# Modulated transformer block: FFN, gated linear attention, softmax attention, merge, FFN

A Trainium2 kernel in raw Bass, and a series of changes to it. Each change is traced through the code, then its result is given.

`build` writes one instruction stream per engine inside a `Block`, and the streams are ordered by counting semaphores whose thresholds carry running bases such as `c0` and `u0`. Modulation weights pass through `mod_pe`, `mod_copy` and `mod_finish` in three groups of six blocks, which fill `modv`, `coef` and `gates`. Each `Norm` squares chunks on the Activation engine into the two slots of `sq`, sums them with a matmul into `ps[c]`, takes the root into `rstd`, and inverts it on the Vector engine; one without `final` then scales into the two slots of `norm_t` and forms high and low parts. Matmuls in the FFNs and projections use weight panels that the Vector engine splits into `wh` and `wl`. Between the two FFNs stand gated linear attention, softmax attention and a merge, and a final norm follows the second.

## The inputs

The reference program's inputs, by name, type and shape:

~~~text
x: float32 [1, 1024, 1024]
c: float32 [1, 1024]
ctx: float32 [1, 256, 1024]
c_ctx: float32 [1024]
w_mod: float32 [1, 1024, 9216]
b_mod: float32 [1, 9216]
g_norm: float32 [1, 3, 1024]
w_ffn_up: float32 [1, 2, 1024, 5632]
w_ffn_down: float32 [1, 2, 2816, 1024]
w_in: float32 [1, 1024, 4384]
g_q: float32 [1, 64]
g_k: float32 [1, 64]
w_decay: float32 [1, 2, 16, 256]
b_decay: float32 [1, 2, 256]
g_gla: float32 [1, 128]
w_branch: float32 [1, 2, 512, 1024]
b_gate: float32 [1, 2048]
w_out: float32 [1, 1024, 1024]
g_final: float32 [1024]
~~~

## The kernel

This version passes the check below. Parts that the changes do not touch are left out, as marked.

~~~python
from contextlib import ExitStack
import concourse.bass as bass
from concourse import mybir
import numpy as np
F32 = mybir.dt.float32
F32R = mybir.dt.float32r
I32 = mybir.dt.int32
ALU = mybir.AluOpType
ACT = mybir.ActivationFunctionType
AX_X = mybir.AxisListType.X
P = 128
D = 1024
KT = D // P
SEQ = 1024
CTX = 256
TOK = SEQ + CTX
D_FF = 2816
EPS = 1e-6
HEADS, KV_HEADS, HD = 8, 2, 64
GLA_HEADS, DK, DV = 4, 64, 128
RANK = 16
GATE_NORM = 16.0
GRID_W = 64
ROPE_THETA = 10000.0
SCALE = HD ** -0.5
LAT = [(0, 512), (512, 512)]
ALL = LAT + [(1024, 256)]
C_Q, C_K, C_V = 0, 512, 640
C_GQ, C_GK, C_GV, C_GZ, C_LOW, C_GATE = 768, 1024, 1280, 1792, 2304, 2336
A_BMOD, A_GNORM, A_GFINAL, A_BGATE, A_C = 0, 72, 96, 104, 120
B_CCTX, B_BDEC, B_GGLA, B_GQ, B_GK = 0, 8, 12, 13, 14
B_ROWS = 15
N_LEVELS = 7
K_ID, K_ONES, K_BLK, K_PERM, K_MASK = 0, 1, 2, 3, 4
N_CONST = K_MASK + N_LEVELS
PANEL0 = 2
CHUNK = 128
N_CHUNKS = TOK // CHUNK
LAT_CHUNKS = SEQ // CHUNK
# ... lines 40 to 62 left out
def build(nc, x, c, ctx_in, c_ctx, w_mod, b_mod, g_norm, w_ffn_up, w_ffn_down, w_in, g_q, g_k,
# ... lines 64 to 66 left out
    def at(name, kb, shape, dt=F32):
        return nc.alloc_sbuf_tensor_at(name, [P, *shape], dt, offset=base + int(kb * 1024))
    def sem(name):
        return stack.enter_context(nc.semaphore(name))
# ... lines 71 to 100 left out
    psum = stack.enter_context(nc.psum_tensor("psum", [P, 8 * 512], F32))
# ... lines 102 to 120 left out
    def split_panel(dve, p, n=1024):
        q, par = p
        dve.wait_ge(raw_loaded[par], 16 * q)
        dve.wait_ge(panel_used, 2 * q + par - 1)
        nc.vector.tensor_copy(wh[:, par, 0:n], raw[:, par, 0:n]).then_inc(panel_split, 1)
        dve.wait_ge(panel_split, 4 * q + 2 * par + 1)
        nc.vector.tensor_tensor(wl[:, par, 0:n], raw[:, par, 0:n], wh[:, par, 0:n].bitcast(F32),
                                ALU.subtract).then_inc(panel_split, 1)
    def pn(p):
        return (p // 2, p % 2)
# ... lines 131 to 141 left out
    MOD_BLOCKS = 9 * D // 512
    MOD_GROUP = MOD_BLOCKS // 3
    MOD_LATE = 4 * MOD_GROUP
# ... lines 145 to 174 left out
    N_VEC_DMA = 12
    def load_pe(pe):
        pe.wait_ge(const_loaded, 16)
        pe.wait_ge(vec_loaded, 16 * N_VEC_DMA)
        pe.transpose(ps[7][:, 0:P], vec_a[:, :], ident).then_inc(cols_ready, 1)
        pe.transpose(ps[7][:, P:P + B_ROWS], vec_b[0:B_ROWS, :], ident[0:B_ROWS, 0:B_ROWS]).then_inc(cols_ready, 1)
        for i in range(TOK // P):
            pe.wait_ge(rows_loaded[i], 16)
            for q in range(2):
                u = 2 * i + q
                if u >= 6:
                    pe.wait_ge(turn_evac_s if q else turn_evac_v, (u - 6) // 2 + 1)
                for k in range(4):
                    mm = pe.transpose(ps[u % 6][:, k * P:(k + 1) * P],
                                      x_rows[:, i, (4 * q + k) * P:(4 * q + k + 1) * P], ident)
                mm.then_inc(turned, 1)
        pe.wait_ge(silu_c_done, 2)
        pe.wait_ge(cols_copied, 3)
        pe.wait_ge(turn_evac_v, 10)
        pe.wait_ge(turn_evac_s, 10)
    def mod_pe(pe, blocks, to_turn):
        def turn(n):
            pe.wait_ge(mod_copied, n + 1)
            for q in range(4):
                m = 4 * (n % MOD_GROUP) + q
                mm = pe.transpose(ps[3 + n // MOD_GROUP][:, 2 * m:2 * m + 2],
                                  mod_row[0:2, n % 2, q * P:(q + 1) * P], ident[0:2, 0:2])
            mm.then_inc(mod_turned, 1)
        for n in blocks:
            if n >= 2:
                pe.wait_ge(mod_copied, n - 1)
            for half in range(2):
                p = 2 * n + half
                pe.wait_ge(mod_loaded[p % 3], 16 * (p // 3 + 1))
                for k in range(4):
                    mm = pe.matmul(ps[6 + n % 2][0:2, :], silu_c[:, 4 * half + k, :], mod_slot(p)[:, k, :],
                                   start=(p % 2 == 0 and k == 0), stop=(p % 2 == 1 and k == 3))
                mm.then_inc(mod_product, 1)
            if n - 2 in to_turn:
                turn(n - 2)
        for n in blocks[-2:]:
            if n in to_turn:
                turn(n)
    def mod_copy(dve, n):
        dve.wait_ge(mod_product, 2 * (n + 1))
        if n >= 2:
            dve.wait_ge(mod_turned, n - 1)
        nc.vector.tensor_copy(mod_row[0:2, n % 2, :], ps[6 + n % 2][0:2, :]).then_inc(mod_copied, 1)
    def mod_finish(dve, i):
        dve.wait_ge(mod_turned, MOD_GROUP * (i + 1))
        nc.vector.tensor_tensor(modv[:, 24 * i:24 * i + 24, :],
                                ps[3 + i][:, 0:48].rearrange("p (n s) -> p n s", s=2),
                                cols_a[:, A_BMOD + 24 * i:A_BMOD + 24 * i + 24].unsqueeze(2)
                                .to_broadcast([P, 24, 2]), ALU.add).then_inc(mod_evac, 1)
        dve.wait_ge(mod_evac, i + 1)
        nc.vector.scalar_tensor_tensor(
            coef[:, i, :, :], modv[:, 8 * (3 * i + 1):8 * (3 * i + 2), :], 1.0,
            cols_a[:, A_GNORM + 8 * i:A_GNORM + 8 * i + 8].unsqueeze(2).to_broadcast([P, 8, 2]),
            ALU.add, ALU.mult).then_inc(coef_done, 1)
        nc.vector.tensor_scalar(gates[:, i, :, :], modv[:, 8 * (3 * i + 2):8 * (3 * i + 3), :],
                                1.0 if i == 1 else 0.5, None, ALU.mult).then_inc(coef_done, 1)
    def turn_evac(nc_copy, q, done):
        for i in range(TOK // P):
# ... lines 238 to 240 left out
    def load_act(act):
        act.wait_ge(cols_copied, 3)
        nc.scalar.activation(silu_c[:, :, 0], cols_a[:, A_C:A_C + 8], ACT.Silu).then_inc(silu_c_done, 1)
        nc.scalar.activation(silu_c[:, :, 1], cols_b[:, B_CCTX:B_CCTX + 8], ACT.Silu).then_inc(silu_c_done, 1)
        def copy(u, o, i):
            act.wait_ge(turned, u + 1)
            return nc.scalar.activation(o, i, ACT.Copy)
        turn_evac(copy, 1, turn_evac_s)
    def load_dve(dve):
        nc.vector.memset(eps, EPS).then_inc(cols_copied, 1)
        dve.wait_ge(cols_ready, 2)
        nc.vector.tensor_copy(cols_a[:, :], ps[7][:, 0:P]).then_inc(cols_copied, 1)
        nc.vector.tensor_copy(cols_b[:, 0:B_ROWS], ps[7][:, P:P + B_ROWS]).then_inc(cols_copied, 1)
        def copy(u, o, i):
            dve.wait_ge(turned, u + 1)
            return nc.vector.tensor_copy(o, i)
        turn_evac(copy, 0, turn_evac_v)
        dve.wait_ge(cols_copied, 3)
    class Norm:
        sq_done, sq_used = sem("sq_done"), sem("sq_used")
        root_done, rstd_done = sem("root_done"), sem("rstd_done")
        scaled, hi_done, lo_done = sem("scaled"), sem("hi_done"), sem("lo_done")
        def __init__(self, c0, i, h, hi, lo, chunks, final=None):
            self.i, self.h, self.hi, self.lo, self.chunks, self.final = i, h, hi, lo, chunks, final
            self.c0, self.u0 = c0, KT * c0
        def normed(self, eng, c):
            eng.wait_ge(self.lo_done, self.u0 + KT * (c + 1))
        def act(self, act, ready):
            def squares(c):
                t0, w = self.chunks[c]
                for k in range(KT):
                    u = c * KT + k
                    ready(act, c, k)
                    if u >= 2:
                        act.wait_ge(self.sq_used, self.u0 + u - 1)
                    nc.scalar.activation(sq[:, u % 2, 0:w], self.h[:, k, t0:t0 + w], ACT.Square)\
                        .then_inc(self.sq_done, 1)
            squares(0)
            for c, (t0, w) in enumerate(self.chunks):
                if c + 1 < len(self.chunks):
                    squares(c + 1)
                act.wait_ge(self.sq_used, self.u0 + KT * (c + 1))
                nc.scalar.activation(rstd[:, t0:t0 + w], ps[c][:, 0:w], ACT.Sqrt, bias=eps, scale=1.0 / D)\
                    .then_inc(self.root_done, 1)
                if self.final is not None:
                    continue
                s = 1 if t0 >= SEQ else 0
                for k in range(KT):
                    u = c * KT + k
                    act.wait_ge(self.scaled, self.u0 + u + 1)
                    nc.scalar.activation(self.hi[:, k, t0:t0 + w], norm_t[:, u % 2, 0:w], ACT.Identity,
                                         bias=modv[:, 8 * 3 * self.i + k, s:s + 1]).then_inc(self.hi_done, 1)
        def pe(self, pe, before=lambda c: None):
            for c, (t0, w) in enumerate(self.chunks):
                before(c)
                for k in range(KT):
                    u = c * KT + k
                    pe.wait_ge(self.sq_done, self.u0 + u + 1)
                    pe.matmul(ps[c][:, 0:w], ones, sq[:, u % 2, 0:w], start=(k == 0), stop=(k == KT - 1))\
                        .then_inc(self.sq_used, 1)
        def dve(self, dve, after=lambda u: None):
            n = len(self.chunks)
            def lo(u):
                c, k = divmod(u, KT)
                t0, w = self.chunks[c]
                s = 1 if t0 >= SEQ else 0
                dve.wait_ge(self.hi_done, self.u0 + u + 1)
                nc.vector.scalar_tensor_tensor(self.lo[:, k, t0:t0 + w], norm_t[:, u % 2, 0:w],
                                               modv[:, 8 * 3 * self.i + k, s:s + 1],
                                               self.hi[:, k, t0:t0 + w].bitcast(F32), ALU.add, ALU.subtract)\
                    .then_inc(self.lo_done, 1)
            for c, (t0, w) in enumerate(self.chunks):
                dve.wait_ge(self.root_done, self.c0 + c + 1)
                nc.vector.reciprocal(rstd[:, t0:t0 + w], rstd[:, t0:t0 + w]).then_inc(self.rstd_done, 1)
                dve.wait_ge(self.rstd_done, self.c0 + c + 1)
                for k in range(KT):
                    u = c * KT + k
                    if self.final is not None:
                        nc.vector.scalar_tensor_tensor(self.final[:, k, t0:t0 + w], self.h[:, k, t0:t0 + w],
                                                       cols_a[:, A_GFINAL + k:A_GFINAL + k + 1],
                                                       rstd[:, t0:t0 + w], ALU.mult, ALU.mult)\
                            .then_inc(self.scaled, 1)
                        continue
                    s = 1 if t0 >= SEQ else 0
                    if u >= 2:
                        dve.wait_ge(self.lo_done, self.u0 + u - 1)
                    nc.vector.scalar_tensor_tensor(norm_t[:, u % 2, 0:w], self.h[:, k, t0:t0 + w],
                                                   coef[:, self.i, k, s:s + 1], rstd[:, t0:t0 + w],
                                                   ALU.mult, ALU.mult).then_inc(self.scaled, 1)
                    if u >= 1:
                        lo(u - 1)
                    after(u)
            if self.final is None:
                lo(n * KT - 1)
    class Ffn:
        GROUPS = D_FF // 256
        def __init__(self, tag, f, gate_i, h, norm, hid_hi, hid_lo, chunks, panel0):
            self.f, self.gate_i, self.h, self.norm = f, gate_i, h, norm
            self.hh, self.hl, self.chunks, self.panel0 = hid_hi, hid_lo, chunks, panel0
            self.up_done = sem(f"up_done_{tag}")
            self.a_free = sem(f"a_free_{tag}")
            self.b_free = sem(f"b_free_{tag}")
            self.hid_done = sem(f"hid_done_{tag}")
            self.down_done = sem(f"down_done_{tag}")
            self.down_free = sem(f"down_free_{tag}")
            self.end_panel = panel0 + 6 * self.GROUPS
            self.down_banks = (6, 7, 5) if len(chunks) == 3 else (6, 7, 2, 5)
            self.n_down = len(self.down_banks)
# ... lines 349 to 368 left out
        def pe(self, pe):
            C = len(self.chunks)
            def body(g, last):
                for j in range(4):
                    t, half = j // 2, j % 2
                    wait_panel(pe, self.panel(g, j))
                    for c, (t0, w) in enumerate(self.chunks):
                        if j == 0:
                            self.norm.normed(pe, c)
                        pe.wait_ge(self.b_free if half else self.a_free, g * (2 * C) + (t * C + c + 1))
                        if j == 1 and c == 2:
                            pe.wait_ge(self.down_free, g * (8 * C) + self.n_down)
                        o = ps[c + 3 * half][:, 0:w]
                        for k in range(KT):
                            mm = three(pe, o, wh[:, self.slot(j), k * P:(k + 1) * P],
                                       wl[:, self.slot(j), k * P:(k + 1) * P],
                                       self.norm.hi[:, k, t0:t0 + w], self.norm.lo[:, k, t0:t0 + w],
                                       k == 0, k == KT - 1)
                        mm.then_inc(self.up_done if c < C - 1 else panel_used, 1)
                for j in range(4, 6):
                    wait_panel(pe, self.panel(g, j))
                    for n in range(4):
                        for c, (t0, w) in enumerate(self.chunks):
                            i = ((j - 4) * 4 + n) * C + c
                            if j == 4 and n == 0:
                                pe.wait_ge(self.hid_done, g * (4 * C) + 2 * (C + c) + 2)
                            pe.wait_ge(self.down_free, g * (8 * C) + (i + 1))
                            o = ps[self.down_banks[i % self.n_down]][:, 0:w]
                            for k in range(2):
                                cols = slice(k * 512 + n * P, k * 512 + (n + 1) * P)
                                mm = three(pe, o, wh[:, self.slot(j), cols], wl[:, self.slot(j), cols],
                                           self.hh[:, k, t0:t0 + w], self.hl[:, k, t0:t0 + w], k == 0, k == 1)
                            mm.then_inc(self.down_done if not (n == 3 and c == C - 1) else panel_used, 1)
            self.run(pe, body)
        def wait_up(self, eng, g, t, half, c):
            C = len(self.chunks)
# ... lines 405 to 408 left out
        def act(self, act):
            C = len(self.chunks)
            act.sem_inc(self.a_free, C)
            def body(g, last):
                for t in range(2):
                    for c, (t0, w) in enumerate(self.chunks):
                        self.wait_up(act, g, t, 0, c)
                        act.wait_ge(self.b_free, g * (2 * C) + (t * C + c + 1))
                        nc.scalar.activation(silu_a[:, c, 0:w], ps[c][:, 0:w], ACT.Silu).then_inc(self.a_free, 1)
            self.run(act, body)
        def dve(self, dve):
            C = len(self.chunks)
            dve.sem_inc(self.b_free, C)
            dve.sem_inc(self.down_free, self.n_down)
            def hidden(g, t):
                for c, (t0, w) in enumerate(self.chunks):
                    u = t * C + c
                    self.wait_up(dve, g, t, 1, c)
                    dve.wait_ge(self.a_free, g * (2 * C) + (u + C + 1))
                    nc.vector.tensor_tensor(prod[:, c % 2, 0:w], silu_a[:, c, 0:w], ps[3 + c][:, 0:w],
                                            ALU.mult).then_inc(self.b_free, 1)
                    dve.wait_ge(self.b_free, g * (2 * C) + (u + C + 1))
                    nc.vector.tensor_copy(self.hh[:, t, t0:t0 + w], prod[:, c % 2, 0:w]).then_inc(self.hid_done, 1)
                    dve.wait_ge(self.hid_done, g * (4 * C) + (2 * u + 1))
                    nc.vector.tensor_tensor(self.hl[:, t, t0:t0 + w], prod[:, c % 2, 0:w],
                                            self.hh[:, t, t0:t0 + w].bitcast(F32), ALU.subtract)\
                        .then_inc(self.hid_done, 1)
            def residual(g, j, ns):
                for n in ns:
                    for c, (t0, w) in enumerate(self.chunks):
                        i = ((j - 4) * 4 + n) * C + c
                        if n == 3 and c == C - 1:
                            dve.wait_ge(panel_used, g * 6 + (self.panel0 + j + 1))
                        else:
                            dve.wait_ge(self.down_done, g * (8 * C - 2) + (i - (j - 4) + 1))
                        s = 1 if t0 >= SEQ else 0
                        k = (j - 4) * 4 + n
                        hk = self.h[:, k, t0:t0 + w]
                        nc.vector.scalar_tensor_tensor(hk, ps[self.down_banks[i % self.n_down]][:, 0:w], gates[:, self.gate_i, k, s:s + 1],
                                                       hk, ALU.mult, ALU.add).then_inc(self.down_free, 1)
            def body(g, last):
                for j in range(6):
                    if j < 4:
                        split_panel(dve, self.panel(g, j + 1))
                    if j in (1, 3):
                        hidden(g, j // 2)
                    if j == 4:
                        dve.wait_ge(self.down_free, g * (8 * C) + self.n_down)
                    if j >= 4:
                        residual(g, j, (0,))
                        if not (last and j == 5):
                            split_panel(dve, self.panel(g, j + 1))
                        residual(g, j, (1, 2, 3))
            self.run(dve, body)
        def wait_end(self, eng):
            eng.wait_ge(self.down_free, self.n_down + 8 * len(self.chunks) * self.GROUPS)
    def result_pe(pe, ready):
        for i in range(SEQ // P):
            ready(pe, i)
# ... lines 468 to 535 left out
    h_dram = nc.dram_tensor("h_saved", (P, KT, SEQ), F32, kind="Internal").ap()
    gate_dram = nc.dram_tensor("gates_saved", (20, P, SEQ), F32, kind="Internal").ap()
# ... lines 538 to 543 left out
    N_KEPT = len(win)
# ... lines 545 to 559 left out
    def win_pe(pe, panel0, norm):
        u = 0
        for i, (_, m, chunks, _) in enumerate(win):
            p = panel0 + i
            wait_panel(pe, pn(p))
            for c, (t0, w) in enumerate(chunks):
                if i == 0:
                    norm.normed(pe, c)
                if u >= 8:
                    pe.wait_ge(win_evac, u - 7)
                for k in range(KT):
                    cols = slice(k * m, (k + 1) * m)
                    mm = three(pe, ps[u % 8][0:m, 0:w], wh[:, p % 2, cols], wl[:, p % 2, cols],
                               norm.hi[:, k, t0:t0 + w], norm.lo[:, k, t0:t0 + w], k == 0, k == KT - 1)
                mm.then_inc(win_done if c < len(chunks) - 1 else panel_used, 1)
                u += 1
    def win_act(act, panel0):
        act.wait_ge(h_saved, 16)
        inner, kept = 0, sum(len(ch) for _, _, ch, _ in win[:N_KEPT])
        for u, (i, c) in enumerate(win_units):
            _, m, chunks, target = win[i]
            t0, w = chunks[c]
            if c < len(chunks) - 1:
                inner += 1
                act.wait_ge(win_done, inner)
            else:
                act.wait_ge(panel_used, panel0 + i + 1)
            src = ps[u % 8][0:m, 0:w]
            if i < N_KEPT:
                nc.scalar.activation(target(t0, w), src, ACT.Copy).then_inc(win_evac, 1)
                continue
            n = u - kept
            if n >= 4:
                act.wait_ge(saved[n % 4], 16 * (n // 4))
            if target < 4:
                nc.scalar.activation(staged[:, n % 4, :], src, ACT.Silu).then_inc(win_evac, 1)
            else:
                b = A_BGATE + target - 4
                nc.scalar.activation(staged[:, n % 4, :], src, ACT.Sigmoid, bias=cols_a[:, b:b + 1])\
                    .then_inc(win_evac, 1)
            act.wait_ge(win_evac, u + 1)
            act.dma_start(gate_dram[target, :, t0:t0 + w], staged[:, n % 4, :]).then_inc(saved[n % 4], 16)
# ... lines 602 to 633 left out
    def gla_state_pe(pe, n_win_units):
# ... lines 635 to 642 left out
        for u, (j, c) in enumerate(dec_units):
# ... lines 644 to 646 left out
            pe.matmul(ps[u % 2][:, 0:w], wdec[0:2 * RANK, j * P:(j + 1) * P], low_f[0:2 * RANK, t0:t0 + w],
                      start=True, stop=True).then_inc(g_logit, 1)
        def turn_keys(s):
            d, ch, _, _ = steps[s]
# ... lines 651 to 672 left out
    def gla_state_act(act):
# ... lines 674 to 676 left out
        for u, (j, c) in enumerate(dec_units):
            t0, w = ALL[c]
            b = cols_b[:, B_BDEC + j:B_BDEC + j + 1]
            act.wait_ge(g_logit, u + 1)
            nc.scalar.activation(la[:, j, t0:t0 + w], ps[u % 2][:, 0:w], ACT.Abs, bias=b).then_inc(g_abs, 1)
        for j in range(4):
            act.wait_ge(g_abs, 3 * (j + 1))
            nc.scalar.activation(la[:, j, :], la[:, j, :], ACT.Exp, scale=-1.0).then_inc(g_exp, 1)
        for j in range(4):
            act.wait_ge(g_exp, j + 1)
            nc.scalar.activation(la[:, j, :], la[:, j, :], ACT.Ln, bias=1.0).then_inc(g_ln, 1)
        act.wait_ge(g_last, 4)
        nc.scalar.activation(elast[:, :, :], last[:, :, :], ACT.Exp, scale=1.0 / GATE_NORM).then_inc(g_elast, 1)
# ... lines 690 to 698 left out
    def gla_state_dve(dve):
        nc.vector.memset(wdec[0:2 * RANK, :], 0.0).then_inc(dec_zero, 1)
        for u, (j, c) in enumerate(dec_units):
# ... lines 702 to 704 left out
            nc.vector.tensor_scalar(cum[:, j, t0:t0 + w], ps[u % 2][:, 0:w], b, 0.0, ALU.add, ALU.min)\
                .then_inc(g_min, 1)
        dve.wait_ge(g_min, len(dec_units))
        for j in range(4):
            dve.wait_ge(g_ln, j + 1)
            nc.vector.tensor_tensor(la[:, j, :], cum[:, j, :], la[:, j, :], ALU.subtract).then_inc(g_la, 1)
            dve.wait_ge(g_la, j + 1)
            for ch in range(N_CHUNKS):
# ... lines 713 to 727 left out
        for j in range(4):
# ... lines 729 to 731 left out
            nc.vector.tensor_tensor(dexp[:, j % 2, :].rearrange("p (n t) -> p n t", t=P), v,
                                    last[:, j, :].unsqueeze(2).to_broadcast([P, N_CHUNKS, P]),
                                    ALU.subtract).then_inc(g_diff, 1)
            if j >= 1:
                decayed_keys(j - 1)
# ... lines 737 to 760 left out
    N_SCORES = N_LEVELS + 1
    def bank_of(par, cc):
        return 2 * (cc // 2) + par
    def gla_intra_pe(pe):
        for hf in range(2):
            for lv in range(N_SCORES):
# ... lines 767 to 772 left out
                if g == 0:
                    pe.wait_ge(g_state, len(steps))
                for cc in range(4):
                    for hd in range(GLA_HEADS):
                        r, t, par = slice(DK * (hd % 2), DK * (hd % 2) + DK), hd // 2, hd % 2
                        tok = slice(cc * P, (cc + 1) * P)
                        lat = slice(hf * 512 + cc * P, hf * 512 + (cc + 1) * P)
                        w = gk_f[r, t, lat] if lv == 0 else kcs[lv % 2][r, t, tok]
                        col = ((cc % 2) * 2 + t) * P
                        mm = pe.matmul(ps[4 * (lv % 2) + bank_of(par, cc)][:, col:col + P], w, qcs[lv % 2][r, t, tok],
                                       start=True, stop=True)
                mm.then_inc(g_sc, 1)
            pe.wait_ge(g_pred, 4 * N_SCORES * (hf + 1))
# ... lines 786 to 788 left out
            for cc in range(4):
                ch = 4 * hf + cc
                for hd in range(GLA_HEADS):
                    r, t, par = slice(DK * (hd % 2), DK * (hd % 2) + DK), hd // 2, hd % 2
                    o = ps[4 + bank_of(par, cc)][:, ((cc % 2) * 2 + t) * P:((cc % 2) * 2 + t + 1) * P]
                    pe.matmul(o, vtok[:, ch, hd * DV:(hd + 1) * DV], scores[:, par, cc, t, :],
                              start=True, stop=False)
                    for d in range(2):
                        mm = pe.matmul(o, states[r, d, ch, t, :], qdec[r, d, t, cc * P:(cc + 1) * P],
                                       start=False, stop=(d == 1))
            mm.then_inc(g_oz, 1)
    def gla_intra_act(act):
        for hf in range(2):
            for d in range(2):
                if hf > 0:
                    act.wait_ge(g_oz, hf)
                tok = slice(hf * 512, (hf + 1) * 512)
                act.wait_ge(g_kt, len(steps))
                nc.scalar.activation(qdec[:, d, :, :], cum[:, 2 * d:2 * d + 2, tok], ACT.Exp,
                                     scale=1.0 / GATE_NORM).then_inc(g_qde, 1)
            for lv in range(1, N_SCORES):
                g = hf * N_LEVELS + lv - 1
                act.wait_ge(g_lq, 8 * g + 8)
                for e in (eqs[lv % 2], eks[lv % 2]):
                    nc.scalar.activation(e[:, :, :], e[:, :, :], ACT.Exp, scale=1.0 / GATE_NORM).then_inc(g_eq, 1)
    def gla_intra_dve(dve):
        dve.wait_ge(g_state, len(steps))
        def outputs(hf):
            dve.wait_ge(g_oz, hf + 1)
            for cp in range(2):
                for par in range(2):
                    src = ps[4 + 2 * cp + par][:, :].rearrange("p (c t i) -> p t c i", c=2, t=2)
                    dst = gla_o[:, par::2, hf * 512 + cp * 256:hf * 512 + cp * 256 + 256]\
                        .rearrange("p t (c i) -> p t c i", c=2)
                    nc.vector.tensor_copy(dst, src).then_inc(g_oc, 1)
        for n in range(4):
            dve.wait_ge(saved[n], 16 * 10)
        for hf in range(2):
            tok = slice(hf * 512, (hf + 1) * 512)
            if hf > 0:
                dve.wait_ge(g_sc, hf * N_SCORES)
            nc.vector.tensor_scalar(qc[:, :, :], gq_f[:, :, tok], 2 * DK ** -0.5, None, ALU.mult).then_inc(g_qk, 2)
            def differences(lv):
                g = hf * N_LEVELS + lv - 1
                if lv >= 3 or hf > 0:
                    dve.wait_ge(g_qk, 2 * (hf * N_SCORES + lv - 1))
                s = CHUNK >> lv
                for t in range(2):
                    def halves(a):
                        v = a.rearrange("p (n r s) -> p n r s", r=2, s=s)
                        return v[:, :, 0, :], v[:, :, 1, :]
                    fl, fr = halves(cum[:, t, tok])
                    bl, br = halves(cum[:, 2 + t, tok])
                    ql, qr = halves(eqs[lv % 2][:, t, :])
                    kl_, kr_ = halves(eks[lv % 2][:, t, :])
                    n = 512 // (2 * s)
                    fref = fl[:, :, s - 1:s].to_broadcast([P, n, s])
                    bref = br[:, :, 0:1].to_broadcast([P, n, s])
                    nc.vector.tensor_tensor(qr, fr, fref, ALU.subtract).then_inc(g_lq, 1)
                    nc.vector.tensor_tensor(ql, bl, bref, ALU.subtract).then_inc(g_lq, 1)
                    nc.vector.tensor_tensor(kl_, fref, fl, ALU.subtract).then_inc(g_lq, 1)
                    nc.vector.tensor_tensor(kr_, bref, br, ALU.subtract).then_inc(g_lq, 1)
            def products(lv):
                g = hf * N_LEVELS + lv - 1
                dve.wait_ge(g_eq, 2 * g + 2)
                if lv >= 2 or hf > 0:
                    dve.wait_ge(g_sc, hf * N_SCORES + lv - 1)
                nc.vector.scalar_tensor_tensor(qcs[lv % 2][:, :, :], gq_f[:, :, tok], DK ** -0.5,
                                               eqs[lv % 2][:, :, :], ALU.mult, ALU.mult).then_inc(g_qk, 1)
                nc.vector.tensor_tensor(kcs[lv % 2][:, :, :], gk_f[:, :, tok], eks[lv % 2][:, :, :], ALU.mult)\
                    .then_inc(g_qk, 1)
            def take(lv):
                g = hf * N_SCORES + lv
                dve.wait_ge(g_sc, g + 1)
                for b in range(4):
                    par, cp = b % 2, b // 2
                    dst = scores[:, par, 2 * cp:2 * cp + 2, :, :].rearrange("p c t i -> p (c t) i")
                    src = ps[4 * (lv % 2) + b][:, :].rearrange("p (n i) -> p n i", i=P)
                    if lv == 0:
                        if hf > 0:
                            dve.wait_ge(g_oz, hf)
                        nc.vector.tensor_copy(dst, src).then_inc(g_pred, 1)
                    else:
                        dve.wait_ge(g_pred, 4 * g + b - 3)
                        m = cst[:, K_MASK + lv - 1:K_MASK + lv, :].bitcast(I32).to_broadcast([P, 4, P])
                        nc.vector.copy_predicated(dst, m, src).then_inc(g_pred, 1)
            differences(1)
# ... lines 876 to 897 left out
    def gla_out_act(act):
        def square(u):
            hd, c = o_units[u]
            if u >= 2:
                act.wait_ge(o_ss, u - 1)
            nc.scalar.activation(sq[:, u % 2, :], gla_o[:, hd, c * 512:(c + 1) * 512], ACT.Square).then_inc(o_sq, 1)
        act.wait_ge(g_oc, 8)
        square(0)
        for u in range(8):
            if u < 7:
                square(u + 1)
            act.wait_ge(o_ss, u + 1)
            nc.scalar.activation(gla_r[:, u, :], ps[u % 4][:, :], ACT.Ln, bias=eps, scale=1.0 / DV).then_inc(o_ln, 1)
        for half in range(2):
            act.wait_ge(o_ln, 4 * half + 4)
            r = gla_r[:, 4 * half:4 * half + 4, :]
            nc.scalar.activation(r, r, ACT.Exp, scale=-0.5).then_inc(o_rs, 1)
    def gla_out_pe(pe):
        for u in range(8):
            pe.wait_ge(o_sq, u + 1)
            if u >= 4:
                pe.wait_ge(o_ln, u - 3)
            pe.matmul(ps[u % 4][:, :], ones, sq[:, u % 2, :], start=True, stop=True).then_inc(o_ss, 1)
    def gla_out_dve(dve):
        dve.wait_ge(z_loaded, 16)
# ... lines 923 to 951 left out
    def qk_act(act):
        def square(u):
            src, _, w = qk_src(qk_units[u])
            if u >= 2:
                act.wait_ge(k_ss, u - 1)
            nc.scalar.activation(qk_sq[:, u % 2, 0:w], src, ACT.Square).then_inc(k_sq, 1)
        for u in range(len(qk_units)):
            square(u)
        act.wait_ge(k_ss, len(qk_units))
        nc.scalar.activation(qk_c[:, :, :], ps[0][:, 0:84].rearrange("p (n h) -> p n h", h=2), ACT.Sqrt,
                             bias=eps, scale=1.0 / HD).then_inc(k_root, 1)
        act.wait_ge(k_inv, 1)
        for dst, n0, n in ((k_r[:, :, :], 0, 10), (q_r[:, 0:16, :], 10, 16), (q_r[:, 16:32, :], 26, 16)):
# ... lines 965 to 1019 left out
    def qk_dve(dve):
        dve.wait_ge(k_root, 1)
        nc.vector.reciprocal(qk_c[:, :, :], qk_c[:, :, :]).then_inc(k_inv, 1)
        dve.wait_ge(o_lo, 8)
        for n in range(3):
# ... lines 1025 to 1029 left out
            nc.vector.tensor_tensor(vv[:, 4 * n:4 * n + m, :, 1, :], src,
                                    vv[:, 4 * n:4 * n + m, :, 0, :].bitcast(F32), ALU.subtract).then_inc(v_lo, 1)
        def low(u):
            kind, t, c = qk_units[u]
            t0, w = ALL[c]
            dve.wait_ge(k_hi, sum(qk_copies[:u + 1]))
            for half in range(2):
# ... lines 1037 to 1039 left out
                if kind == "q":
                    hd = 2 * t + half
                    nc.vector.tensor_tensor(qs[other, hd, t0:t0 + w], r, qs[own, hd, t0:t0 + w].bitcast(F32),
                                            ALU.subtract).then_inc(k_lo, 1)
                else:
                    for o in (own, other):
                        nc.vector.tensor_tensor(kl[o, half, t0:t0 + w], r, kh[own, half, t0:t0 + w].bitcast(F32),
                                                ALU.subtract).then_inc(k_lo, 1)
        dve.wait_ge(rope_loaded, 16)
        m = 0
# ... lines 1050 to 1074 left out
    N_K_LO = sum(qk_copies)
# ... lines 1076 to 1079 left out
    Q_BLOCKS = SEQ // P
    N_STEP = HEADS * Q_BLOCKS
    N_PAIR = N_STEP // 2
    TGROUPS = [(0, 4), (4, 8), (8, 10)]
    TG = len(TGROUPS)
    K_TILES = TOK // P
# ... lines 1086 to 1145 left out
    def att_act(act):
# ... lines 1147 to 1152 left out
        def exp_latent(i):
            nc.scalar.activation(probs[i % 3][:, 0:SEQ], latent_scores(i), ACT.Exp, bias=nmax[:, i:i + 1],
                                 scale=SCALE, accum_out=rs[:, i, 0:1]).then_inc(exp_lat, 1)
        def high(i, groups):
            v = i // 2
            if v >= 2:
                act.wait_ge(pv_done, v - 1)
            for r in groups:
                a, b = TGROUPS[r]
                act.wait_ge(t_done, TG * i + r + 1)
                nc.scalar.activation(pth[:, v % 2, a:b, (i % 2) * P:(i % 2 + 1) * P],
                                     turned_of(i, r).rearrange("p (k q) -> p k q", q=P), ACT.Copy).then_inc(p_hi, 1)
# ... lines 1165 to 1181 left out
    def att_dve(dve):
        def maxima(i):
# ... lines 1184 to 1186 left out
            nc.vector.reduce_max(mtot[:, i, 1:2], context_scores, AX_X).then_inc(mx_done, 1)
        def bias(i):
            dve.wait_ge(mx_done, 2 * (i + 1))
            nc.vector.tensor_scalar(nmax[:, i:i + 1], mtot[:, i, 0:1], mtot[:, i, 1:2], -SCALE, ALU.max, ALU.mult)\
                .then_inc(nm_done, 1)
        def low(i, r):
# ... lines 1193 to 1196 left out
            nc.vector.tensor_tensor(ptl[:, v % 2, a:b, q], turned_of(i, r).rearrange("p (k q) -> p k q", q=P),
                                    pth[:, v % 2, a:b, q].bitcast(F32), ALU.subtract).then_inc(p_lo, 1)
        def total(i):
            dve.wait_ge(exp_ctx, i + 1)
            dve.wait_ge(exp_lat, i + 1)
            nc.vector.tensor_tensor(rtot[:, i:i + 1], rs[:, i, 0:1], rs[:, i, 1:2], ALU.add).then_inc(rt_done, 1)
        def inverse(i):
            dve.wait_ge(rt_done, i + 1)
            nc.vector.reciprocal(rinv[:, i:i + 1], rtot[:, i:i + 1]).then_inc(ri_done, 1)
        def diagonal(i):
            dve.wait_ge(ri_done, i + 1)
            if i >= 2:
                dve.wait_ge(t_done, TG * (i - 1))
            nc.vector.tensor_scalar(diag[:, i % 2, :], ident, rinv[:, i:i + 1], None, ALU.mult).then_inc(dg_done, 1)
        def finish(v, stage):
            hd, qb = divmod(v, Q_BLOCKS // 2)
# ... lines 1213 to 1221 left out
            else:
                dve.wait_ge(a_hi, v + 1)
                nc.vector.tensor_tensor(al[rows, hd // 2, q], att_t[rows, 1, v % 2, :],
                                        ah[rows, hd // 2, q].bitcast(F32), ALU.subtract).then_inc(a_lo, 1)
        for i in range(N_STEP + 5):
            before = 1 <= i <= N_STEP
# ... lines 1228 to 1293 left out
    def merge_dve(dve, panel0):
        split_panel(dve, pn(panel0))
        for n in range(KT):
# ... lines 1297 to 1308 left out
            for c, (t0, w) in enumerate(LAT):
# ... lines 1310 to 1316 left out
                nc.vector.tensor_tensor(ml[:, n, t0:t0 + w], ma[:, c, :], mh[:, n, t0:t0 + w].bitcast(F32),
                                        ALU.subtract).then_inc(m_lo, 1)
        for n in range(KT):
            p = panel0 + KT + n
# ... lines 1321 to 1324 left out
            for c, (t0, w) in enumerate(LAT):
# ... lines 1326 to 1330 left out
                nc.vector.scalar_tensor_tensor(hk, ps[(2 * n + c) % 8][:, :], gates[:, 1, n, 0:1], hk,
                                               ALU.mult, ALU.add).then_inc(w_res, 1)
    norm0 = Norm(0, 0, h0, nh0, nl0, ALL)
    ffn0 = Ffn("f0", 0, 0, h0, norm0, hidh0, hidl0, ALL, PANEL0)
    norm1 = Norm(3, 1, h0, nh0, nl0, ALL)
    win_p0 = ffn0.end_panel
    merge_p0 = win_p0 + len(win)
    norm2 = Norm(6, 2, h1, n1h, n1l, LAT)
    ffn1_p0 = merge_p0 + 2 * KT
    ffn1 = Ffn("f1", 1, 2, h1, norm2, hidh1, hidl1, LAT, ffn1_p0)
    norm3 = Norm(8, 0, h1, None, None, LAT, final=y_fin)
    def once(f):
        return lambda eng, c, k: f(eng) if (c, k) == (0, 0) else None
    block = stack.enter_context(nc.Block())
    @block.sync
    def _(sp):
        load_sp(sp)
        ffn0.sp(sp)
        win_sp(sp, win_p0, ffn0, norm1)
        gla_setup_sp(sp)
        gla_out_sp(sp)
        qk_sp(sp)
        merge_sp(sp, merge_p0)
        ffn1.sp(sp)
        result_sp(sp)
    @block.scalar
    def _(act):
        load_act(act)
        def ready0(act):
            act.wait_ge(turn_evac_v, 10)
            act.wait_ge(turn_evac_s, 10)
            act.wait_ge(coef_done, 2)
        norm0.act(act, once(ready0))
        ffn0.act(act)
        norm1.act(act, once(ffn0.wait_end))
        win_act(act, win_p0)
        gla_state_act(act)
        gla_intra_act(act)
        gla_out_act(act)
        qk_act(act)
        att_act(act)
        norm2.act(act, once(lambda a: a.wait_ge(w_res, 16)))
        ffn1.act(act)
        norm3.act(act, once(ffn1.wait_end))
        result_copy(act, 1, lambda o, i: nc.scalar.activation(o, i, ACT.Copy), fin_evac_s)
    @block.tensor
    def _(pe):
        pe.sem_inc(panel_used, PANEL0)
        load_pe(pe)
        mod_pe(pe, range(0, MOD_GROUP), range(0, MOD_GROUP))
        norm0.pe(pe, lambda c: mod_pe(pe, range(MOD_GROUP, MOD_GROUP + 2), ()) if c == 2 else None)
        mod_pe(pe, range(MOD_GROUP + 2, 2 * MOD_GROUP), range(MOD_GROUP, 2 * MOD_GROUP))
        ffn0.pe(pe)
        norm1.pe(pe)
        win_pe(pe, win_p0, norm1)
        gla_state_pe(pe, len(win_units))
        gla_intra_pe(pe)
        gla_out_pe(pe)
        qk_pe(pe)
        att_pe(pe)
        merge_pe(pe, merge_p0)
        norm2.pe(pe)
        ffn1.pe(pe)
        norm3.pe(pe)
        result_pe(pe, lambda pe, i: pe.wait_ge(norm3.scaled, norm3.u0 + KT * (1 + i // 4)) if i % 4 == 0 else None)
    @block.vector
    def _(dve):
        dve.sem_inc(panel_split, 2 * PANEL0)
        load_dve(dve)
        dve.wait_ge(turn_evac_s, 10)
        for n in range(MOD_GROUP):
            mod_copy(dve, n)
        mod_finish(dve, 0)
        due = {3: 6, 5: 7, 11: 8, 14: 9, 18: 10, 22: 11}
        norm0.dve(dve, lambda u: mod_copy(dve, due[u]) if u in due else None)
        split_panel(dve, pn(PANEL0))
        mod_finish(dve, 1)
        ffn0.dve(dve)
        ffn0.wait_end(dve)
        split_panel(dve, pn(win_p0))
        norm1.dve(dve)
        win_dve(dve, win_p0)
        dve.wait_ge(win_evac, len(win_units))
        gla_state_dve(dve)
        gla_intra_dve(dve)
        gla_out_dve(dve)
        qk_dve(dve)
        att_dve(dve)
        merge_dve(dve, merge_p0)
        dve.wait_ge(w_res, 16)
        split_panel(dve, pn(ffn1_p0))
        norm2.dve(dve)
        ffn1.dve(dve)
        ffn1.wait_end(dve)
        norm3.dve(dve)
        result_copy(dve, 0, lambda o, i: nc.vector.tensor_copy(o, i), fin_evac_v)
    stack.close()
_INS = ["x", "c", "ctx", "c_ctx", "w_mod", "b_mod", "g_norm", "w_ffn_up", "w_ffn_down", "w_in", "g_q", "g_k",
        "w_decay", "b_decay", "g_gla", "w_branch", "b_gate", "w_out", "g_final"]
_OUTS = [((1, SEQ, D), "float32")]
def kernel(**inputs):
# ... lines 1432 to 1434 left out
    from concourse.bass_utils import run_bass_kernel_spmd as _run
    nc = _bacc.Bacc("TRN2", target_bir_lowering=False, num_devices=1)
    arrays, args = {}, []
    given = {name: _np.ascontiguousarray(inputs[name]) for name in _INS}
    given["shape_consts"] = shape_constants()
    given["rope_tables"] = rope_tables()
    for name, a in given.items():
        arrays[f"in_{name}_dram"] = a
        args.append(nc.dram_tensor(f"in_{name}_dram", a.shape, _mybir.dt.from_np(a.dtype), kind="ExternalInput").ap())
    for i, (shape, dtype) in enumerate(_OUTS):
        dt = _mybir.dt.from_np(_np.dtype(dtype))
        args.append(nc.dram_tensor(f"out_{i}_dram", shape, dt, kind="ExternalOutput").ap())
# ... lines 1447 to 1451 left out
~~~

## The check

Each version is built for the chip and then run in the instruction-level simulator with its race detector on. The run must end, and the outputs must be finite and agree with the reference within bounds. A version can fail by a data race (a PSUM bank conflict among them), a semaphore race, a deadlock, NaN or inf, wrong values, a read of memory that it has not written, or a refusal by the build. The simulator fills memory that was never written with NaN and refuses most reads of bytes that still belong to an earlier tile.

## Change 1, to the kernel above

~~~diff
--- before.py
+++ after.py
@@ -265,40 +265,56 @@
             self.c0, self.u0 = c0, KT * c0
         def normed(self, eng, c):
             eng.wait_ge(self.lo_done, self.u0 + KT * (c + 1))
-        def act(self, act, ready):
-            def squares(c):
+        def act(self, act, ready, early=False):
+            C = len(self.chunks)
+            def square(c, k):
                 t0, w = self.chunks[c]
-                for k in range(KT):
-                    u = c * KT + k
-                    ready(act, c, k)
-                    if u >= 2:
-                        act.wait_ge(self.sq_used, self.u0 + u - 1)
-                    nc.scalar.activation(sq[:, u % 2, 0:w], self.h[:, k, t0:t0 + w], ACT.Square)\
-                        .then_inc(self.sq_done, 1)
-            squares(0)
-            for c, (t0, w) in enumerate(self.chunks):
-                if c + 1 < len(self.chunks):
-                    squares(c + 1)
+                u = c * KT + k
+                ready(act, c, k)
+                if u >= 2:
+                    act.wait_ge(self.sq_used, self.u0 + u - 1)
+                nc.scalar.activation(sq[:, u % 2, 0:w], self.h[:, k, t0:t0 + w], ACT.Square)\
+                    .then_inc(self.sq_done, 1)
+            def root(c):
+                t0, w = self.chunks[c]
                 act.wait_ge(self.sq_used, self.u0 + KT * (c + 1))
                 nc.scalar.activation(rstd[:, t0:t0 + w], ps[c][:, 0:w], ACT.Sqrt, bias=eps, scale=1.0 / D)\
                     .then_inc(self.root_done, 1)
-                if self.final is not None:
-                    continue
+            def high(c, k):
+                t0, w = self.chunks[c]
                 s = 1 if t0 >= SEQ else 0
+                u = c * KT + k
+                act.wait_ge(self.scaled, self.u0 + u + 1)
+                nc.scalar.activation(self.hi[:, k, t0:t0 + w], norm_t[:, u % 2, 0:w], ACT.Identity,
+                                     bias=modv[:, 8 * 3 * self.i + k, s:s + 1]).then_inc(self.hi_done, 1)
+            if early:
+                for c in range(C):
+                    for k in range(KT):
+                        square(c, k)
+                    root(c)
+            else:
                 for k in range(KT):
-                    u = c * KT + k
-                    act.wait_ge(self.scaled, self.u0 + u + 1)
-                    nc.scalar.activation(self.hi[:, k, t0:t0 + w], norm_t[:, u % 2, 0:w], ACT.Identity,
-                                         bias=modv[:, 8 * 3 * self.i + k, s:s + 1]).then_inc(self.hi_done, 1)
-        def pe(self, pe, before=lambda c: None):
+                    square(0, k)
+            for c in range(C):
+                if not early:
+                    root(c)
+                for k in range(KT):
+                    if self.final is None:
+                        high(c, k)
+                    if c + 1 < C and not early:
+                        square(c + 1, k)
+        def pe(self, pe):
             for c, (t0, w) in enumerate(self.chunks):
-                before(c)
                 for k in range(KT):
                     u = c * KT + k
                     pe.wait_ge(self.sq_done, self.u0 + u + 1)
                     pe.matmul(ps[c][:, 0:w], ones, sq[:, u % 2, 0:w], start=(k == 0), stop=(k == KT - 1))\
                         .then_inc(self.sq_used, 1)
-        def dve(self, dve, after=lambda u: None):
+        def inverse(self, dve, c):
+            t0, w = self.chunks[c]
+            dve.wait_ge(self.root_done, self.c0 + c + 1)
+            nc.vector.reciprocal(rstd[:, t0:t0 + w], rstd[:, t0:t0 + w]).then_inc(self.rstd_done, 1)
+        def dve(self, dve, after=lambda u: None, early=False):
             n = len(self.chunks)
             def lo(u):
                 c, k = divmod(u, KT)
@@ -310,8 +326,8 @@
                                                self.hi[:, k, t0:t0 + w].bitcast(F32), ALU.add, ALU.subtract)\
                     .then_inc(self.lo_done, 1)
             for c, (t0, w) in enumerate(self.chunks):
-                dve.wait_ge(self.root_done, self.c0 + c + 1)
-                nc.vector.reciprocal(rstd[:, t0:t0 + w], rstd[:, t0:t0 + w]).then_inc(self.rstd_done, 1)
+                if not early:
+                    self.inverse(dve, c)
                 dve.wait_ge(self.rstd_done, self.c0 + c + 1)
                 for k in range(KT):
                     u = c * KT + k
@@ -1359,8 +1375,7 @@
         def ready0(act):
             act.wait_ge(turn_evac_v, 10)
             act.wait_ge(turn_evac_s, 10)
-            act.wait_ge(coef_done, 2)
-        norm0.act(act, once(ready0))
+        norm0.act(act, once(ready0), early=True)
         ffn0.act(act)
         norm1.act(act, once(ffn0.wait_end))
         win_act(act, win_p0)
@@ -1377,9 +1392,9 @@
     def _(pe):
         pe.sem_inc(panel_used, PANEL0)
         load_pe(pe)
+        norm0.pe(pe)
         mod_pe(pe, range(0, MOD_GROUP), range(0, MOD_GROUP))
-        norm0.pe(pe, lambda c: mod_pe(pe, range(MOD_GROUP, MOD_GROUP + 2), ()) if c == 2 else None)
-        mod_pe(pe, range(MOD_GROUP + 2, 2 * MOD_GROUP), range(MOD_GROUP, 2 * MOD_GROUP))
+        mod_pe(pe, range(MOD_GROUP, 2 * MOD_GROUP), range(MOD_GROUP, 2 * MOD_GROUP))
         ffn0.pe(pe)
         norm1.pe(pe)
         win_pe(pe, win_p0, norm1)
@@ -1398,12 +1413,16 @@
         dve.sem_inc(panel_split, 2 * PANEL0)
         load_dve(dve)
         dve.wait_ge(turn_evac_s, 10)
+        for c in range(len(ALL)):
+            norm0.inverse(dve, c)
         for n in range(MOD_GROUP):
             mod_copy(dve, n)
         mod_finish(dve, 0)
-        due = {3: 6, 5: 7, 11: 8, 14: 9, 18: 10, 22: 11}
-        norm0.dve(dve, lambda u: mod_copy(dve, due[u]) if u in due else None)
+        due = {4: 6, 9: 7, 13: 8, 18: 9}
+        norm0.dve(dve, lambda u: mod_copy(dve, due[u]) if u in due else None, early=True)
         split_panel(dve, pn(PANEL0))
+        for n in range(MOD_GROUP + len(due), 2 * MOD_GROUP):
+            mod_copy(dve, n)
         mod_finish(dve, 1)
         ffn0.dve(dve)
         ffn0.wait_end(dve)
~~~

The change adds an `early` mode in which `norm0` computes squares, roots and reciprocals before the modulation blocks, interleaves `square` with `high` elsewhere, and drops the `coef_done` wait from `ready0`. Two things are to be checked: whether `mod_finish`'s write of `coef` has completed before `norm0.dve` reads it, and whether the new `mod_copy` order and `mod_pe` can always satisfy each other's waits.

`mod_finish(dve, 0)` waits for `mod_evac` at 1, then writes `coef[:, 0, :, :]` and adds one to `coef_done`; the `gates` product follows. `norm0.dve` comes next on the Vector queue and reads `coef[:, self.i, k, s:s + 1]` as a scalar. Its wait is `rstd_done` at 1, which the `norm0.inverse` calls raise before the first `mod_copy`. Formerly `ready0` held the first square on `coef_done` 2, so `root_done` and `rstd_done` implied the `coef` write. That line is gone, so no wait orders this read behind the write.

The modulation counts do meet: `mod_copy(8)` needs `mod_turned` 7 from `turn(6)`, which needs `mod_copied` 7 from `mod_copy(6)`.

The race detector therefore stops at the first scaling of `h0`. The Trainium skill's VectorE page gives same-engine order no read-after-write safety, though it measured one intervening Vector instruction removing the stale read. The `gates` product intervenes here, so by that measurement the broken rule is the check's, with no harm to a chip.

Verdict: it fails with a data race.

Result: the version failed with a data race.

~~~text
RaceCondition: Single-core race (core 0)
READ(coef_72) without proper synchronization with prior op WRITE(coef_72) which is DVE instruction #24, but this READ is only synchronized with DVE instructions through #23.
Prior Instruction I-10913 : DVE TensorScalarPtr wait:S[mod_evac]>=1 out=[dt.float32@coef_72_set:[[48, 128], [1, 16]]] in=[dt.float32@modv_71_set+16:[[144, 128], [1, 16]], 1, dt.float32@cols_a_69_set+72:[[128, 128], [1, 8], [0, 2]]] op0=AluOpType.add reverse0=False op1=AluOpType.mult reverse1=False apply_transpose=False is_tensor_scalar_addr=False is_scalar_tensor_tensor=True is_tensor_tensor_scan=False negate_second_output=False  update:S[coef_done]++1
[cut]
~~~

## Change 2, to the kernel above

~~~diff
--- before.py
+++ after.py
@@ -833,21 +833,20 @@
                 if lv >= 3 or hf > 0:
                     dve.wait_ge(g_qk, 2 * (hf * N_SCORES + lv - 1))
                 s = CHUNK >> lv
-                for t in range(2):
-                    def halves(a):
-                        v = a.rearrange("p (n r s) -> p n r s", r=2, s=s)
-                        return v[:, :, 0, :], v[:, :, 1, :]
-                    fl, fr = halves(cum[:, t, tok])
-                    bl, br = halves(cum[:, 2 + t, tok])
-                    ql, qr = halves(eqs[lv % 2][:, t, :])
-                    kl_, kr_ = halves(eks[lv % 2][:, t, :])
-                    n = 512 // (2 * s)
-                    fref = fl[:, :, s - 1:s].to_broadcast([P, n, s])
-                    bref = br[:, :, 0:1].to_broadcast([P, n, s])
-                    nc.vector.tensor_tensor(qr, fr, fref, ALU.subtract).then_inc(g_lq, 1)
-                    nc.vector.tensor_tensor(ql, bl, bref, ALU.subtract).then_inc(g_lq, 1)
-                    nc.vector.tensor_tensor(kl_, fref, fl, ALU.subtract).then_inc(g_lq, 1)
-                    nc.vector.tensor_tensor(kr_, bref, br, ALU.subtract).then_inc(g_lq, 1)
+                def halves(a):
+                    v = a.rearrange("p t (n r s) -> p t n r s", r=2, s=s)
+                    return v[:, :, :, 0, :], v[:, :, :, 1, :]
+                fl, fr = halves(cum[:, 0:2, tok])
+                bl, br = halves(cum[:, 2:4, tok])
+                ql, qr = halves(eqs[lv % 2][:, :, :])
+                kl_, kr_ = halves(eks[lv % 2][:, :, :])
+                n = 512 // (2 * s)
+                fref = fl[:, :, :, s - 1:s].to_broadcast([P, 2, n, s])
+                bref = br[:, :, :, 0:1].to_broadcast([P, 2, n, s])
+                nc.vector.tensor_tensor(qr, fr, fref, ALU.subtract).then_inc(g_lq, 1)
+                nc.vector.tensor_tensor(ql, bl, bref, ALU.subtract).then_inc(g_lq, 1)
+                nc.vector.tensor_tensor(kl_, fref, fl, ALU.subtract).then_inc(g_lq, 1)
+                nc.vector.tensor_tensor(kr_, bref, br, ALU.subtract).then_inc(g_lq, 1)
             def products(lv):
                 g = hf * N_LEVELS + lv - 1
                 dve.wait_ge(g_eq, 2 * g + 2)
~~~

The change replaces the per-`t` loop in `differences` with four `tensor_tensor` subtractions per level, each covering both values of `t`. Two things are to be checked: whether the `g_lq` increments per level reach the value `gla_intra_act` waits for, and whether the widened views of `cum`, `eqs` and `eks` are legal operands addressing the same elements as before.

`differences` now issues four `tensor_tensor` calls per level, each with `.then_inc(g_lq, 1)`; the loop over `t` issued eight. `gla_intra_act` still holds `act.wait_ge(g_lq, 8 * g + 8)`. In the first half `g` is `lv - 1`, so level 1 asks for 8, the differences of two levels, and level 2 asks for 16, the differences of levels 1 to 4.

`differences(4)` waits for `g_qk` at 2 * 3 = 6. The `qc` scaling gives 2 and `products(1)` gives 2, so `products(2)` has to complete first. `products(2)` waits for `g_eq` at 2 * 1 + 2 = 4. Level 1's two exponentials give 2, and the other two are level 2's, behind the wait for 16. Without `differences(4)`, `g_lq` is at most 12. Activation waits for Vector and Vector waits for Activation: a deadlock.

The views are harmless: `cum[:, 0:2, tok]` and `cum[:, 2:4, tok]` index the old `t` and `2 + t`, and each reference keeps its own `t` and `n`.

Verdict: it deadlocks.

Result: the version deadlocked.

~~~text
DeadlockException: Deadlock detected!
simulate(): machine quiescent with 17 timeline(s) still parked — deadlock:
  core 0 I-11967: parked on SemWait { wait: SyncWait { sync_type: semaphore, id: 171, ant_name: Some("g_eq"), wait_mode: sem_ge_imm, wait_value: Some(4), wait_reg: None }, receive_overhead_ns: 11 }
  core 0 I-1272: parked on SemWait { wait: SyncWait { sync_type: semaphore, id: 170, ant_name: Some("g_lq"), wait_mode: sem_ge_imm, wait_value: Some(16), wait_reg: None }, receive_overhead_ns: 8 }
  core 0 I-1273: parked on DeviceAcquire { device: Engine { engine: Activation, component: WAIT_STAGE }, role: OTHER, parts: DeviceParts { mask: 65535, mode: 0 } }
  core 0 I-1275: parked on DeviceAcquire { device: Engine { engine: Activation, component: WAIT_STAGE }, role: OTHER, parts: DeviceParts { mask: 65535, mode: 0 } }
[cut]
~~~

## Change 3, to the kernel above

~~~diff
--- before.py
+++ after.py
@@ -265,41 +265,59 @@
             self.c0, self.u0 = c0, KT * c0
         def normed(self, eng, c):
             eng.wait_ge(self.lo_done, self.u0 + KT * (c + 1))
-        def act(self, act, ready):
-            def squares(c):
+        def act(self, act, ready, early=False):
+            C = len(self.chunks)
+            def square(c, k):
                 t0, w = self.chunks[c]
-                for k in range(KT):
-                    u = c * KT + k
-                    ready(act, c, k)
-                    if u >= 2:
-                        act.wait_ge(self.sq_used, self.u0 + u - 1)
-                    nc.scalar.activation(sq[:, u % 2, 0:w], self.h[:, k, t0:t0 + w], ACT.Square)\
-                        .then_inc(self.sq_done, 1)
-            squares(0)
-            for c, (t0, w) in enumerate(self.chunks):
-                if c + 1 < len(self.chunks):
-                    squares(c + 1)
+                u = c * KT + k
+                ready(act, c, k)
+                if u >= 2:
+                    act.wait_ge(self.sq_used, self.u0 + u - 1)
+                nc.scalar.activation(sq[:, u % 2, 0:w], self.h[:, k, t0:t0 + w], ACT.Square)\
+                    .then_inc(self.sq_done, 1)
+            def root(c):
+                t0, w = self.chunks[c]
                 act.wait_ge(self.sq_used, self.u0 + KT * (c + 1))
                 nc.scalar.activation(rstd[:, t0:t0 + w], ps[c][:, 0:w], ACT.Sqrt, bias=eps, scale=1.0 / D)\
                     .then_inc(self.root_done, 1)
-                if self.final is not None:
-                    continue
+            def high(c, k):
+                t0, w = self.chunks[c]
                 s = 1 if t0 >= SEQ else 0
+                u = c * KT + k
+                act.wait_ge(self.scaled, self.u0 + u + 1)
+                nc.scalar.activation(self.hi[:, k, t0:t0 + w], norm_t[:, u % 2, 0:w], ACT.Identity,
+                                     bias=modv[:, 8 * 3 * self.i + k, s:s + 1]).then_inc(self.hi_done, 1)
+            if early:
+                for c in range(C):
+                    for k in range(KT):
+                        square(c, k)
+                    root(c)
+            else:
                 for k in range(KT):
-                    u = c * KT + k
-                    act.wait_ge(self.scaled, self.u0 + u + 1)
-                    nc.scalar.activation(self.hi[:, k, t0:t0 + w], norm_t[:, u % 2, 0:w], ACT.Identity,
-                                         bias=modv[:, 8 * 3 * self.i + k, s:s + 1]).then_inc(self.hi_done, 1)
-        def pe(self, pe, before=lambda c: None):
+                    square(0, k)
+            for c in range(C):
+                if not early:
+                    root(c)
+                for k in range(KT):
+                    if self.final is None:
+                        high(c, k)
+                    if c + 1 < C and not early:
+                        square(c + 1, k)
+        def pe(self, pe):
             for c, (t0, w) in enumerate(self.chunks):
-                before(c)
                 for k in range(KT):
                     u = c * KT + k
                     pe.wait_ge(self.sq_done, self.u0 + u + 1)
                     pe.matmul(ps[c][:, 0:w], ones, sq[:, u % 2, 0:w], start=(k == 0), stop=(k == KT - 1))\
                         .then_inc(self.sq_used, 1)
-        def dve(self, dve, after=lambda u: None):
+        def inverse(self, dve, c):
+            t0, w = self.chunks[c]
+            dve.wait_ge(self.root_done, self.c0 + c + 1)
+            nc.vector.reciprocal(rstd[:, t0:t0 + w], rstd[:, t0:t0 + w]).then_inc(self.rstd_done, 1)
+        def dve(self, dve, after=lambda u: None, early=False):
             n = len(self.chunks)
+            if self.final is None:
+                dve.wait_ge(coef_done, 2 * (self.i + 1))
             def lo(u):
                 c, k = divmod(u, KT)
                 t0, w = self.chunks[c]
@@ -310,8 +328,8 @@
                                                self.hi[:, k, t0:t0 + w].bitcast(F32), ALU.add, ALU.subtract)\
                     .then_inc(self.lo_done, 1)
             for c, (t0, w) in enumerate(self.chunks):
-                dve.wait_ge(self.root_done, self.c0 + c + 1)
-                nc.vector.reciprocal(rstd[:, t0:t0 + w], rstd[:, t0:t0 + w]).then_inc(self.rstd_done, 1)
+                if not early:
+                    self.inverse(dve, c)
                 dve.wait_ge(self.rstd_done, self.c0 + c + 1)
                 for k in range(KT):
                     u = c * KT + k
@@ -1359,8 +1377,7 @@
         def ready0(act):
             act.wait_ge(turn_evac_v, 10)
             act.wait_ge(turn_evac_s, 10)
-            act.wait_ge(coef_done, 2)
-        norm0.act(act, once(ready0))
+        norm0.act(act, once(ready0), early=True)
         ffn0.act(act)
         norm1.act(act, once(ffn0.wait_end))
         win_act(act, win_p0)
@@ -1377,9 +1394,9 @@
     def _(pe):
         pe.sem_inc(panel_used, PANEL0)
         load_pe(pe)
+        norm0.pe(pe)
         mod_pe(pe, range(0, MOD_GROUP), range(0, MOD_GROUP))
-        norm0.pe(pe, lambda c: mod_pe(pe, range(MOD_GROUP, MOD_GROUP + 2), ()) if c == 2 else None)
-        mod_pe(pe, range(MOD_GROUP + 2, 2 * MOD_GROUP), range(MOD_GROUP, 2 * MOD_GROUP))
+        mod_pe(pe, range(MOD_GROUP, 2 * MOD_GROUP), range(MOD_GROUP, 2 * MOD_GROUP))
         ffn0.pe(pe)
         norm1.pe(pe)
         win_pe(pe, win_p0, norm1)
@@ -1398,12 +1415,16 @@
         dve.sem_inc(panel_split, 2 * PANEL0)
         load_dve(dve)
         dve.wait_ge(turn_evac_s, 10)
+        for c in range(len(ALL)):
+            norm0.inverse(dve, c)
         for n in range(MOD_GROUP):
             mod_copy(dve, n)
         mod_finish(dve, 0)
-        due = {3: 6, 5: 7, 11: 8, 14: 9, 18: 10, 22: 11}
-        norm0.dve(dve, lambda u: mod_copy(dve, due[u]) if u in due else None)
+        due = {4: 6, 9: 7, 13: 8, 18: 9}
+        norm0.dve(dve, lambda u: mod_copy(dve, due[u]) if u in due else None, early=True)
         split_panel(dve, pn(PANEL0))
+        for n in range(MOD_GROUP + len(due), 2 * MOD_GROUP):
+            mod_copy(dve, n)
         mod_finish(dve, 1)
         ffn0.dve(dve)
         ffn0.wait_end(dve)
~~~

The change gives `Norm` an `early` mode that `norm0` uses ahead of the modulation blocks, interleaves `square` with `high` otherwise, and moves the `coef_done` wait into `Norm.dve`. Two things are to be checked: whether `coef_done` at `2 * (self.i + 1)` is reachable and covers the `coef` slice each norm reads, and whether the reordered `mod_copy` and `mod_pe` calls wait on each other without a cycle.

`mod_finish(i)` adds two to `coef_done`, one with the `coef` write and one with `gates`, so `2 * (self.i + 1)` includes slice `i`. Call 0 stands before `norm0.dve` and gives 2; call 1 stands before `ffn0.dve`, ahead of `norm1.dve`, and gives 4. The passing kernel's `norm2.dve` already reads `coef[:, 2, k, s:s + 1]`, and `mod_finish` writes that slice on `nc.vector`. Its call therefore stands earlier in the same FIFO queue and gives 6.

The Vector stream first inverts three chunks, needing `root_done` 1 to 3. Those roots need `sq_used` from `norm0.pe`, which now precedes both `mod_pe` calls and waits only for squares. In the second group, block `n` and `turn(n - 2)` need `mod_copied` `n - 1`, and `mod_copy(n)` needs that block's product and `mod_turned` `n - 1`. Copies 6 to 9 fall inside `norm0.dve`; 10 and 11 follow and meet `turn(8)` and `turn(9)`. Each wait points to an earlier step. Scaling of unit `u` waits for `lo` of unit `u - 2`, which waits for that unit's `high`, and `high` waits for the scaling of its own unit. An interleaved `square` waits for `sq_used`, from matmuls that wait only for squares, so the order holds.

Verdict: it passes the check.

Result: the version passed the check.

## Change 4, on top of change 3

~~~diff
--- before.py
+++ after.py
@@ -328,8 +328,8 @@
                                                self.hi[:, k, t0:t0 + w].bitcast(F32), ALU.add, ALU.subtract)\
                     .then_inc(self.lo_done, 1)
             for c, (t0, w) in enumerate(self.chunks):
-                if not early:
-                    self.inverse(dve, c)
+                dve.wait_ge(self.root_done, self.c0 + c + 1)
+                nc.vector.reciprocal(rstd[:, t0:t0 + w], rstd[:, t0:t0 + w]).then_inc(self.rstd_done, 1)
                 dve.wait_ge(self.rstd_done, self.c0 + c + 1)
                 for k in range(KT):
                     u = c * KT + k
~~~

The change makes `Norm.dve` wait on `root_done` and issue the reciprocal of `rstd` for every chunk whatever the value of `early`. Two things are to be checked: whether each `rstd` chunk of `norm0` is inverted exactly once before it scales `h0`, and whether every `rstd_done` threshold, including those of later norms, is reached only after the reciprocal it stands for.

In the version it starts from, the Vector stream calls `norm0.inverse(dve, c)` for the three chunks before any `mod_copy`, and `early=True` kept `Norm.dve` from inverting again. The new loop issues the reciprocal for every chunk. Each `rstd` chunk of `norm0` is thus inverted twice, which returns the root itself, and `h0` is multiplied by the root. That value fault would show only when outputs are compared.

The three early calls leave `rstd_done` at 3. For chunk 0 the loop's reciprocal writes `rstd[:, 0:512]` and brings the count to 4, but the next wait asks for `self.c0 + c + 1`, which is 1 and already met. The following `scalar_tensor_tensor` reads `rstd[:, 0:512]` directly behind the write, and unit 0 has no `lo_done` wait. The Trainium skill's VectorE page says the drain between Vector instructions does not make such a read safe. The data race is met here, at the first scaling. `norm1` inherits it: `norm0` ends at 6, so thresholds 4 to 6 are met before its reciprocals.

Verdict: it fails with a data race.

Result: the version failed with a data race.

~~~text
RaceCondition: Single-core race (core 0)
READ(rstd_68) without proper synchronization with prior op WRITE(rstd_68) which is DVE instruction #26, but this READ is only synchronized with DVE instructions through #25.
Prior Instruction I-10917 : DVE Reciprocal wait:S[root_done]>=1 out=[dt.float32@rstd_68_set:[[1280, 128], [1, 512]]] in=[dt.float32@rstd_68_set:[[1280, 128], [1, 512]]]  update:S[rstd_done]++1
[cut]
~~~
